# A change to a kernel

A Trainium2 kernel in Tile for eight cores. Each change is traced through the code before it is run; then its result is given, and at the end why.

## The inputs

From the reference program:

~~~python
D_MODEL = 1024
BATCH = 1
SEQ = 256
DEPTH = 2
GRID_W = 64
CTX_LEN = 256
N_MIXERS = 2
EPS = 1e-6
N_MOD = 6
M_HEADS = 8
M_DK = 64
M_DV = 128
M_CHUNK = 64
M_CONV = 3
M_F_BIAS = 3.5
H_HEADS = 8
H_DK = 128
H_DV = 128
H_CHUNK = 32
FFN_HIDDEN = 2816
N_EXPERTS = 8
TOP_K = 2
EXPERT_HIDDEN = 2816
F32 = jnp.float32
kernel_name = 'hybrid_mlstm_hgrn2_moe_dit'
_drawn_inputs = setup_float32
def setup_float32(seed: int = 0) -> dict:
    key = jax.random.key(0)
    keys = jax.random.split(key, 24)
    D = D_MODEL
    n_even = (DEPTH + 1) // 2
    n_odd = DEPTH // 2
    m_in = 2 * M_HEADS * M_DK + 2 * M_HEADS * M_DV + 4 * M_HEADS
    h_in = 3 * H_HEADS * H_DK + 2 * H_HEADS * H_DV
    def nrm(k, shape, scale):
        return jax.random.normal(k, shape, jnp.float32) * scale
    gate_offset = jnp.tile(jnp.array([0.0, M_F_BIAS, 0.0, M_F_BIAS], jnp.float32)[:, None], (1, M_HEADS))
    return {
        'x': nrm(keys[0], (BATCH, SEQ, D), 1.0),
        'c': nrm(keys[1], (BATCH, D), 1.0),
        'ctx': nrm(keys[2], (BATCH, CTX_LEN, D), 1.0),
        'c_ctx': nrm(keys[3], (D,), 1.0),
        'mod_w': nrm(keys[4], (DEPTH, D, N_MOD * D), 0.5 * D ** -0.5),
        'mod_b': nrm(keys[5], (DEPTH, N_MOD * D), 0.02),
        'norm_g': 1.0 + nrm(keys[6], (DEPTH, 4, D), 0.1),
        'm_w_in': nrm(keys[7], (n_even, D, m_in), D ** -0.5),
        'm_b_gate': gate_offset + nrm(keys[8], (n_even, 4, M_HEADS), 0.5),
        'm_w_conv': nrm(keys[9], (n_even, M_CONV, 2 * M_HEADS * M_DK), M_CONV ** -0.5),
        'm_g_head': 1.0 + nrm(keys[10], (n_even, M_HEADS * M_DV), 0.1),
        'm_w_out': nrm(keys[11], (n_even, M_HEADS * M_DV, D), (M_HEADS * M_DV) ** -0.5),
        'h_w_in': nrm(keys[12], (n_odd, D, h_in), D ** -0.5),
        'h_b_f': nrm(keys[13], (n_odd, 2, H_HEADS * H_DK), 0.1),
        'h_lb_raw': nrm(keys[14], (n_odd, 2, H_HEADS * H_DK), 1.0),
        'h_g_head': 1.0 + nrm(keys[15], (n_odd, H_HEADS * H_DV), 0.1),
        'h_w_out': nrm(keys[16], (n_odd, H_HEADS * H_DV, D), (H_HEADS * H_DV) ** -0.5),
        'f_w_gu': nrm(keys[17], (n_even, D, 2 * FFN_HIDDEN), D ** -0.5),
        'f_w_down': nrm(keys[18], (n_even, FFN_HIDDEN, D), FFN_HIDDEN ** -0.5),
        'e_w_router': nrm(keys[19], (n_odd, D, N_EXPERTS), D ** -0.5),
        'e_b_router': nrm(keys[20], (n_odd, N_EXPERTS), 0.01),
        'e_w_gu': nrm(keys[21], (n_odd, N_EXPERTS, D, 2 * EXPERT_HIDDEN), D ** -0.5),
        'e_w_down': nrm(keys[22], (n_odd, N_EXPERTS, EXPERT_HIDDEN, D), EXPERT_HIDDEN ** -0.5),
    }
def setup_float32(seed=0):
    import zlib
    import numpy as np
    out = dict(_drawn_inputs(seed))
    spreads = {}
    factors = {'h_b_f': 2.876, 'e_b_router': 8.0}
    for name, (base, spread) in spreads.items():
        noise = np.random.default_rng([zlib.crc32(name.encode()), seed]).standard_normal(out[name].shape)
        drawn = base * np.exp(spread * noise) if base else spread * noise
        out[name] = jnp.asarray(drawn.astype(out[name].dtype))
    for name, factor in factors.items():
        out[name] = (out[name] * factor).astype(out[name].dtype)
    return out
def setup_inputs():
    return {k: jnp.asarray(v).astype(jnp.bfloat16) for k, v in setup_float32(0).items()}
~~~

## The kernel

This version passes the check below. Parts that the changes do not touch are left out, as marked.

~~~python
import numpy as np
import ml_dtypes
import concourse.bass as bass
import concourse.tile as tile
from concourse import mybir
BF = mybir.dt.bfloat16
HF = mybir.dt.float16
F32 = mybir.dt.float32
U32 = mybir.dt.uint32
ACT = mybir.ActivationFunctionType
ALU = mybir.AluOpType
GROUPS = [list(range(8))]
ALL = ("core_a", "core_b", "hbm")
EPS = 1e-6
KMAP = list(range(8))
def input_shard_spec():
    return {
        "c": (None, ALL),
        "c_ctx": (ALL,),
        "mod_w": (None, ALL, None),
        "m_b_gate": (None, None, ALL),
        "m_g_head": (None, ALL),
# ... lines 23 to 30 left out
    ident = np.eye(n, dtype=np.float32)
# ... lines 32 to 56 left out
        same = (sp // (2 * h)) == blk
# ... lines 58 to 63 left out
    def perm(m):
        return m[:, pos][:, :, pos]
# ... lines 66 to 72 left out
def kernel(tc, ins, outs, dbg=None):
    nc = tc.nc
    v, sc, gp, pe, sy = nc.vector, nc.scalar, nc.gpsimd, nc.tensor, nc.sync
# ... lines 76 to 82 left out
    def dump(name, ap):
        if dbg is not None and name in dbg:
            gp.dma_start(out=dbg[name][tuple(slice(None) for _ in ap.shape)], in_=ap)
    def bcast(ap_row, n):
        return ap_row.partition_broadcast(n)
    from contextlib import ExitStack
    es = ExitStack()
    W = es.enter_context(tc.sbuf_pool(name="W", bufs=1))
    egu = [None] * 8
    O_EARLY = 56320
    O_A = 90112
    parts = W.tile([17, 12288], HF, name="parts", offset=O_EARLY)
    X = W.tile([128, 4, 1024], BF, name="X", offset=O_EARLY + 24576)
    modw = W.tile([128, 2, 6144], BF, name="modw", offset=O_A)
    mwin = W.tile([128, 8, 416], BF, name="mwin", offset=O_A + 24576)
    mwout = W.tile([128, 8, 1024], BF, name="mwout", offset=O_A + 31232)
    class Arena:
        def __init__(self, base, size):
            self.cur, self.end = base, base + size
        def tile(self, shape, dt, name, at=None):
            n = int(np.prod(shape[1:])) * mybir.dt.size(dt)
            n = (n + 31) // 32 * 32
            off = self.cur if at is None else at
            if at is None:
                self.cur += n
            assert off + n <= self.end, (name, off + n, self.end)
            return W.tile(shape, dt, name=name, offset=off)
    K = es.enter_context(tc.sbuf_pool(name="K", bufs=1))
    C1 = K.tile([128, 832], BF, name="C1")
    C3 = K.tile([128, 512], F32, name="C3")
    ident, cauf, caub, suff, sufb, ones = [C1[:, i * 128:(i + 1) * 128] for i in range(6)]
# ... lines 114 to 118 left out
    def bank(dt=F32, n=512):
        return ps.tile([128, n], dt, name="bank", tag="bank")
    def side_bank():
        return psx.tile([128, 512], F32, name="side", tag="side")
    LNEXP, SILU = "natural_log_exp_and_others", "silu_and_others"
    tab = {"load": None, "uses": []}
    def behind(inst, first):
        tc.add_manual_dep(inst.ins, first.ins.name, mybir.DependencyInfo(mybir.DependencyClass.NoSync, mybir.DependencyReason.DATA), reason="order")
    def table(name, *also):
        ld = sc.preload_act_table_set(name)
        for u in tab["uses"] + list(also) + ([tab["load"]] if tab["load"] else []):
            behind(ld, u)
        tab["load"], tab["uses"] = ld, []
    def act(out, in_, func, **kw):
        r = sc.activation(out=out, in_=in_, func=func, **kw)
        if func in (ACT.Exp, ACT.Ln, ACT.Silu, ACT.Tanh):
            behind(r, tab["load"])
            tab["uses"].append(r)
        return r
    def sigmoid(dst, src, tmp, first=None):
        a = act(tmp, src, ACT.Exp, scale=-1.0)
        if first is not None:
            behind(a, first)
        act(tmp, tmp, ACT.Ln, bias=1.0)
        act(dst, tmp, ACT.Exp, scale=-1.0)
    def keep_warm(n, *first):
        b = side_bank()
        for _ in range(n):
            m = pe.matmul(b[:], lhsT=ident, rhs=C1[:, 0:512], start=True, stop=True)
            for f in first:
                behind(m, f)
    def after(dma, ins):
        tc.add_manual_dep(dma.ins, ins.ins.name, mybir.DependencyInfo(mybir.DependencyClass.Sync, mybir.DependencyReason.DATA), reason="pace")
    silc = K.tile([128, 32], HF, name="silc")
    v.memset(silc[:], 0.0)
    epst = K.tile([128, 1], F32, name="epst")
    v.memset(epst[:], EPS)
    craw = K.tile([128, 2], BF, name="craw")
# ... lines 157 to 160 left out
    sc.dma_start(out=C1[:], in_=c1d[:, :])
# ... lines 162 to 165 left out
    gp.dma_start(out=parts[16:17, :], in_=ins["mod_b"].rearrange("a d -> (a d)").unsqueeze(0))
    ngr = K.tile([8, 1024], BF, name="ngr")
    sc.dma_start(out=ngr[:], in_=ins["norm_g"].rearrange("a b d -> (a b) d"))
    sc.dma_start(out=C3[:], in_=c3d[:, :])
    identh = K.tile([128, 128], HF, name="identh")
    v.tensor_copy(out=identh[:], in_=ident)
    gbias = K.tile([128, 1], BF, name="gbias")
    v.memset(gbias[:], 0.0)
    for i, g in enumerate((0, 2, 1, 3)):
        gp.dma_start(out=gbias[32 * i:32 * i + 1, :], in_=ins["m_b_gate"][0, g:g + 1, 0:1])
    wconv = K.tile([128, 3], BF, name="wconv")
    ghm = K.tile([128, 128], BF, name="ghm")
    ghh = K.tile([128, 128], BF, name="ghh")
    oneh = K.tile([128, 8], F32, name="oneh")
    hbf = K.tile([1, 256], BF, name="hbf")
    brt = K.tile([32, 8], BF, name="brt")
    wrt = K.tile([128, 8, 8], BF, name="wrt")
    res = K.tile([128, 8, 64], F32, name="res")
    resb = K.tile([64, 1024], BF, name="resb")
    gq = K.tile([128, 3, 256], BF, name="gq")
# ... lines 186 to 192 left out
        after(sy.dma_start(out=modw[:, 0, 2048:6144], in_=ins["mod_w"][0, :, 2048:6144]), gate)
        after(sy.dma_start(out=modw[:, 1, :], in_=ins["mod_w"][1]), gate)
        after(sy.dma_start(out=ghm[:], in_=bcast(ins["m_g_head"][0, :], 128)), gate)
        after(sy.dma_start(out=mwout[:], in_=ins["m_w_out"][0].rearrange("(k p) c -> p k c", p=128)), gate)
        after(sy.dma_start(out=resb[0:32, :], in_=ins["x"][0, bass.ds(pid * 32, 32), :]), gate)
        after(sy.dma_start(out=resb[32:64, :], in_=ins["ctx"][0, bass.ds(pid * 32, 32), :]), gate)
        for q in range(4):
            after(sy.dma_start(out=gq[q * 32:q * 32 + 32, :, :], in_=ins["norm_g"][1, 1:4, q * 256:q * 256 + 256].partition_broadcast(32)), gate)
    neghalf = K.tile([128, 4], F32, name="neghalf")
    v.memset(neghalf[:], -0.5)
    zeros = K.tile([128, 512], F32, name="zeros")
    v.memset(zeros[:], 0.0)
    onesf = K.tile([128, 128], F32, name="onesf")
    v.memset(onesf[:], 1.0)
    junk = K.tile([128, 1024], BF, name="junk")
    def allgather(dst, src, pat, **sizes):
        with tc.collective(replica_groups=GROUPS, shared_outs=[dst], sems=1) as cc:
            (r,) = cc.sems
            inc = cc.remote_dma_broadcast_einops(dst, src, remote_sem=r, repeat=pat, sizes=sizes or None)
            cc.wait_inc(r, inc, acquire=[dst])
    def alltoall(dst, src, pat, **sizes):
        with tc.collective(replica_groups=GROUPS, shared_outs=[dst], sems=1) as cc:
            (r,) = cc.sems
            inc = cc.remote_dma_broadcast_einops(dst, src, remote_sem=r, rearrange=pat, sizes=sizes or None)
            cc.wait_inc(r, inc, acquire=[dst])
    def pow_rstd(dst, src, n, scale):
        act(dst, src, ACT.Ln, scale=scale, bias=epst[0:dst.shape[0], :])
        act(dst, dst, ACT.Exp, scale=-0.5)
    sigc = K.tile([128, 2], F32, name="sigc")
    sigmoid(sigc[:], craw[:], sigc[:])
    v.tensor_tensor(out=silc[:, 0:2], in0=sigc[:], in1=craw[:], op=ALU.mult)
    pm0 = W.tile([128, 512], HF, name="pm0", offset=50176)
    pm1 = W.tile([128, 2560], HF, name="pm1", offset=51200)
    def mod_part(pm, c0, c1, act_first=None):
        n = (c1 - c0) // 2048
        first = None
# ... lines 229 to 238 left out
        with tc.collective(replica_groups=GROUPS, shared_outs=[parts[0:16, c0:c1]], sems=1) as cc:
# ... lines 240 to 242 left out
            for q in range(4):
                inc += cc.remote_dma_broadcast_einops(dst[:, :, q, :], pm[32 * q:32 * q + 2, :].rearrange("p (g f) -> p g f", f=512),
                                                      remote_sem=r, repeat="R p g f -> S (R p) g f")
            cc.wait_inc(r, inc, acquire=[parts[0:16, c0:c1]])
        return first
    mod_part(pm0, 0, 2048)
# ... lines 249 to 251 left out
    for kk in range(8):
        k = KMAP[kk]
        pe.matmul(bg[:, kk * 8:kk * 8 + 8], lhsT=ngr[:, k * 128:(k + 1) * 128], rhs=ident[0:8, 0:8], start=True, stop=True)
    ngf = K.tile([128, 8, 8], F32, name="ngf")
# ... lines 256 to 258 left out
    def mod_mm(*args, **kw):
        m = pe.matmul(*args, **kw)
        if tab.get("pe_first"):
            behind(m, tab["pe_first"])
        return m
    mod_dve = []
    def mod_feat(*specs):
# ... lines 266 to 271 left out
        for i, (layer, slab, kind, nidx) in enumerate(specs):
            t = K.tile([128, 8, 2], F32, name=f"mod{layer}{slab}")
# ... lines 274 to 285 left out
    A = Arena(0, 50176)
    junkv = A.tile([128, 1024], BF, name="junkv")
    uT = A.tile([128, 8, 512], HF, name="uT")
    ss = A.tile([128, 4], F32, name="ss")
    rs = A.tile([128, 4], F32, name="rs")
# ... lines 291 to 296 left out
    dgr = A.tile([128, 4, 128], HF, name="dgr")
    for i in range(4):
        behind(v.tensor_scalar(out=dgr[:, i], in0=ident, scalar1=rs[:, i:i + 1], scalar2=None, op0=ALU.mult), last_sc[0])
    for kk in range(8):
# ... lines 301 to 305 left out
        sc.activation(out=uT[:, kk, 0:256], in_=b[:, 0:256], func=ACT.Identity, scale=SC1[:, kk, 1:2], bias=SH1[:, kk, 1:2])
        v.tensor_scalar(out=uT[:, kk, 256:512], in0=b[:, 256:512], scalar1=SC1[:, kk, 0:1], scalar2=SH1[:, kk, 0:1], op0=ALU.mult, op1=ALU.add)
    dump("uT", uT[:])
    wg = A.tile([128, 8, 97], BF, name="wg")
# ... lines 310 to 314 left out
    gbf = A.tile([128, 1], F32, name="gbf")
    v.tensor_copy(out=gbf[:], in_=gbias[:])
    wcf = A.tile([128, 3], F32, name="wcf")
    v.tensor_copy(out=wcf[:], in_=wconv[:])
    QK = bank()
    for kk in range(8):
        pe.matmul(QK[:], lhsT=mwin[:, KMAP[kk], 0:128], rhs=uT[:, kk, :], start=(kk == 0), stop=(kk == 7))
    cv = A.tile([128, 512], F32, name="cv")
    qk = A.tile([128, 512], HF, name="qk")
# ... lines 324 to 328 left out
    G = bank()
    for kk in range(8):
# ... lines 331 to 338 left out
    gi = A.tile([33, 512], F32, name="gi")
    lf = A.tile([33, 512], F32, name="lf")
    ex = A.tile([33, 512], F32, name="ex")
    bb = A.tile([33, 512], F32, name="bb")
    mm = A.tile([33, 512], F32, name="mm")
    cc_ = A.tile([33, 512], F32, name="cc_")
    nat = A.tile([33, 512], F32, name="nat")
    def halves(ap, rev=False):
        a = ap.rearrange("p (s t) -> p s t", s=2)
        return a[:, :, ::-1] if rev else a
# ... lines 349 to 364 left out
    cols = A.tile([128, 8, 2], F32, name="cols")
# ... lines 366 to 380 left out
    sgq = A.tile([128, 512], F32, name="sgq")
    sigmoid(sgq[:], cv[:], sgq[:], gi_ins)
    v.tensor_tensor(out=qk[:], in0=cv[:], in1=sgq[:], op=ALU.mult)
    vt = A.tile([128, 4, 128], HF, name="vt")
    go = A.tile([128, 4, 128], F32, name="go")
    for i in range(0, 4, 2):
        b2 = vo[i // 2][:].rearrange("p (i f) -> p i f", i=2)
        behind(sc.copy(out=vt[:, i:i + 2], in_=b2[:, :, 0:128]), gi_ins)
# ... lines 389 to 392 left out
    kT = A.tile([64, 512], HF, name="kT")
    v.tensor_scalar(out=kT[:], in0=kb_[0:64, :], scalar1=0.125, scalar2=None, op0=ALU.mult)
    flo = A.tile([128, 4, 2], F32, name="flo")
    P = [A.tile([128, 4, 512], HF, name=f"P{d}") for d in range(2)]
# ... lines 397 to 402 left out
    S = []
# ... lines 404 to 426 left out
    gp.tensor_tensor(out=lf[:], in0=bb[:], in1=mm[:], op=ALU.add)
    columns(lf, 4, last_mask, last_p)
    act(flo[:], cols[:, 4:8, :], ACT.Exp, scale=-1.0)
    gg = A.tile([128, 4, 128], HF, name="gg")
    gp.tensor_tensor(out=gg[:], in0=go[:], in1=ghm[:].unsqueeze(1).to_broadcast([128, 4, 128]), op=ALU.mult)
    fgu = W.tile([128, 8, 704], BF, name="fgu", offset=O_A + 47616)
    fdn = W.tile([128, 3, 1024], BF, name="fdn", offset=O_A + 58880)
    hwin = W.tile([128, 8, 640], BF, name="hwin", offset=O_A + 65536)
    fg = ins["f_w_gu"][0].rearrange("(k p) c -> p k c", p=128)
    after(sy.dma_start(out=fgu[:, :, 0:352], in_=fg[:, :, bass.ds(pid * 352, 352)]), pm_first)
    after(sy.dma_start(out=fgu[:, :, 352:704], in_=fg[:, :, bass.ds(pid * 352 + 2816, 352)]), pm_first)
    after(sy.dma_start(out=fdn[:, 0:2, :], in_=ins["f_w_down"][0, 0:256, :].rearrange("(k p) c -> p k c", p=128)), pm_first)
    after(sy.dma_start(out=fdn[0:96, 2, :], in_=ins["f_w_down"][0, 256:352, :]), pm_first)
    after(sy.dma_start(out=ghh[:], in_=bcast(ins["h_g_head"][0, :], 128)), pm_first)
    after(sy.dma_start(out=oneh[:], in_=ohd[bass.ds(pid, 1), :].flatten().partition_broadcast(128)), pm_first)
    after(sy.dma_start(out=hbf[:], in_=ins["h_b_f"][0:1].rearrange("a d c -> a (d c)")), pm_first)
    after(sy.dma_start(out=brt[:], in_=bcast(ins["e_b_router"][0, :], 32)), pm_first)
    after(sy.dma_start(out=wrt[:], in_=ins["e_w_router"][0].rearrange("(k p) e -> p k e", p=128)), pm_first)
    hT = A.tile([128, 8, 64], HF, name="hT")
    den = A.tile([128, 4, 2], F32, name="den")
    hh = A.tile([128, 4, 128], F32, name="hh")
    hb = A.tile([128, 4, 128], HF, name="hb")
    hs = A.tile([128, 4], F32, name="hs")
    hr = A.tile([128, 4], F32, name="hr")
# ... lines 451 to 466 left out
    def mod_tok_quarter(slab, gqi, name, plus_one=False):
# ... lines 468 to 471 left out
        g = K.tile([128, 256], F32, name=name)
        if gqi is None:
            v.tensor_copy(out=g[:], in_=b[:, 0:256])
        elif plus_one:
            v.scalar_tensor_tensor(out=g[:], in0=b[:, 0:256], scalar=1.0, in1=gq[:, gqi, :], op0=ALU.add, op1=ALU.mult)
        else:
            v.tensor_tensor(out=g[:], in0=b[:, 0:256], in1=gq[:, gqi, :], op=ALU.mult)
        return g
    tb = bank(BF)
    for kk in range(8):
        mod_mm(tb[:, kk * 64:kk * 64 + 64], lhsT=resb[:, kk * 128:kk * 128 + 128], rhs=ident[0:64, 0:64], is_transpose=True, start=True, stop=True)
    mod_dve.append(v.tensor_copy(out=res[:].rearrange("p a b -> p (a b)"), in_=tb[:]))
    sc.activation(out=den[:].rearrange("p a b -> p (a b)"), in_=denb[:, 0:8], func=ACT.Abs)
    v.tensor_tensor(out=den[:], in0=den[:], in1=flo[:], op=ALU.max)
    v.reciprocal(out=den[:], in_=den[:])
    for t in range(4):
        c0 = (t % 2) * 256
        num = nums[t // 2]
        sc.activation(out=hh[:, t], in_=num[:, c0:c0 + 128], func=ACT.Copy, scale=den[:, t, 0:1])
        v.scalar_tensor_tensor(out=hh[:, t], in0=num[:, c0 + 128:c0 + 256], scalar=den[:, t, 1:2], in1=hh[:, t], op0=ALU.mult, op1=ALU.add)
        if t < 2:
            sc.activation(out=junk[:, 0:128], in_=hh[:, t], func=ACT.Square, accum_out=hs[:, t:t + 1])
        else:
            v.scalar_tensor_tensor(out=junkv[:, 0:128], in0=hh[:, t], scalar=1.0, in1=hh[:, t], op0=ALU.mult, op1=ALU.mult, accum_out=hs[:, t:t + 1])
    pow_rstd(hr[:], hs[:], 4, 1.0 / 128)
    for t in range(4):
# ... lines 498 to 500 left out
        mod_dve.clear()
        last_tr = pe.transpose(hTb[:, t * 128:(t + 1) * 128], hb[:, t], identh)
    sc.copy(out=hT[:, :, 32:64], in_=hTb[:, 0:256].rearrange("p (s j) -> p s j", s=8))
    v.tensor_copy(out=hT[:, :, 0:32], in_=hTb[:, 256:512].rearrange("p (s j) -> p s j", s=8))
    dump("cols", cols[:]); dump("hh", hh[:])
    hall = K.tile([128, 8, 64], HF, name="hall")
    keep_warm(6, last_tr)
    alltoall(hall[:], hT[:], "R p S f -> S p R f")
    st = K.tile([128, 8], F32, name="st")
    uTl = K.tile([128, 8, 64], HF, name="uTl")
    tmp = K.tile([128, 512], F32, name="tmp")
    sqt = K.tile([128, 512], BF, name="sqt")
    rT = K.tile([128, 64], F32, name="rT")
    def rms(src, n, mat):
        sc.activation(out=junk[:, 0:n], in_=src, func=ACT.Square, accum_out=st[:, 0:1])
        b = bank()
        pe.matmul(b[:, 0:1], lhsT=mat, rhs=st[:, 0:1], start=True, stop=True)
        pow_rstd(st[:, 1:2], b[:, 0:1], 1, 1.0)
        return st[:, 1:2]
    def residual(dst, y, gate, n, mat):
        r = rms(y, n, mat)
        v.scalar_tensor_tensor(out=tmp[:, 0:n], in0=y, scalar=r, in1=gate, op0=ALU.mult, op1=ALU.mult)
        v.tensor_tensor(out=dst, in0=dst, in1=tmp[:, 0:n], op=ALU.add)
    def rms_T(src):
        sc.activation(out=sqt[:], in_=src, func=ACT.Square)
        b = bank()
        for kk in range(8):
            rms_mm[0] = pe.matmul(b[:, 0:64], lhsT=ones, rhs=sqt[:, kk * 64:kk * 64 + 64], start=(kk == 0), stop=(kk == 7))
        pow_rstd(rT[:], b[:, 0:64], 64, 1.0 / 1024)
        return rT[:].unsqueeze(1).to_broadcast([128, 8, 64])
    rms_mm = [None]
    tok = lambda ap: ap.rearrange("p (k t) -> p k t", t=64)
    grp = lambda ap: ap.rearrange("p (a l) -> p a l", l=32)
    gbc = lambda t, k0=0, k1=8: t[:, k0:k1, :].rearrange("p k g -> p (k g)").unsqueeze(2).to_broadcast([128, 2 * (k1 - k0), 32])
    resf = res[:].rearrange("p a b -> p (a b)")
    def residual_T(y, gate):
        v.tensor_tensor(out=grp(tmp[:]), in0=grp(y), in1=gbc(gate), op=ALU.mult)
        r = rms_T(y)
        v.tensor_tensor(out=tok(tmp[:]), in0=tok(tmp[:]), in1=r, op=ALU.mult)
        v.tensor_tensor(out=resf, in0=resf, in1=tmp[:], op=ALU.add)
    def send_uT(SH, SC, dst):
        r = rms_T(resf)
        tab["pe_first"] = rms_mm[0]
        v.tensor_tensor(out=grp(tmp[:]), in0=grp(resf), in1=gbc(SC), op=ALU.mult)
        with tc.collective(replica_groups=GROUPS, shared_outs=[d[:] for d in dst], sems=2) as cc:
            incs = []
            for h in range(2):
                hs_ = slice(h * 256, h * 256 + 256)
                v.tensor_tensor(out=tok(tmp[:, hs_]), in0=tok(tmp[:, hs_]), in1=rT[:].unsqueeze(1).to_broadcast([128, 4, 64]), op=ALU.mult)
                u_ = uTl[:, 4 * h:4 * h + 4, :]
                v.tensor_tensor(out=u_.rearrange("p k (g l) -> p (k g) l", g=2), in0=grp(tmp[:, hs_]), in1=gbc(SH, 4 * h, 4 * h + 4), op=ALU.add)
                incs.append(cc.remote_dma_broadcast_einops(dst[h][:], u_, remote_sem=cc.sems[h], repeat="R p k f -> S p R k f"))
            for h in range(2):
                cc.wait_inc(cc.sems[h], incs[h], acquire=[dst[h][:]])
# ... lines 555 to 561 left out
    for i, base in enumerate((2048, 3072, 1024, 4096, 0)):
        after(sy.dma_start(out=hwin[:, :, i * 128:(i + 1) * 128], in_=hw[:, :, bass.ds(pid * 128 + base, 128)]), yfirst)
    residual_T(y[:], GT0a)
    dump("res1", resf)
    B = Arena(0, 56320)
    U2 = [B.tile([128, 8, 4, 64], HF, name=f"U2{h}") for h in range(2)]
# ... lines 568 to 574 left out
    aT = B.tile([128, 3, 512], HF, name="aT")
    ffn_first = None
    sg = B.tile([128, 3, 512], HF, name="sg")
    for m in range(3):
        msz = 128 if m < 2 else 96
        bgt, bup = bank(), bank()
        for h in range(2):
            for (b, off) in ((bgt, 0), (bup, 352)):
                for kk in range(4 * h, 4 * h + 4):
                    ffn_mm = pe.matmul(b[0:msz, :], lhsT=fgu[:, kk, off + m * 128:off + m * 128 + msz], rhs=U2[h][:, :, kk % 4, :], start=(kk == 0), stop=(kk == 7))
                    ffn_first = ffn_first or ffn_mm
        act(sg[0:msz, m], bgt[0:msz, :], ACT.Silu)
        v.tensor_tensor(out=aT[0:msz, m], in0=sg[0:msz, m], in1=bup[0:msz, :], op=ALU.mult)
    table(LNEXP)
    Yp = [B.tile([128, 8, 4, 64], HF, name=f"Yp{h}") for h in range(2)]
    D = [B.tile([128, 8, 256], HF, name=f"D{h}") for h in range(2)]
    with tc.collective(replica_groups=GROUPS, shared_outs=[d[:] for d in D], sems=2) as cc:
        incs = []
        for h in range(2):
            for f4 in range(4):
                b = bank()
                ft = 4 * h + f4
                for m in range(3):
                    msz = 128 if m < 2 else 96
                    pe.matmul(b[:], lhsT=fdn[0:msz, m, ft * 128:ft * 128 + 128], rhs=aT[0:msz, m, :], start=(m == 0), stop=(m == 2))
                (v.tensor_copy if ft % 2 else sc.copy)(out=Yp[h][:, :, f4, :], in_=tok(b[:]))
            incs.append(cc.remote_dma_broadcast_einops(D[h][:], Yp[h][:].rearrange("p s a l -> p s (a l)"), remote_sem=cc.sems[h], rearrange="R p S f -> S p R f"))
        for h in range(2):
            cc.wait_inc(cc.sems[h], incs[h], acquire=[D[h][:]])
    y = bank()
    for h in range(2):
        for r in range(8):
            pe.matmul(y[:, h * 256:h * 256 + 256], lhsT=ident, rhs=D[h][:, r, :], start=(r == 0), stop=(r == 7))
    residual_T(y[:], GT0b)
    dump("res2", resf)
    U3 = [W.tile([128, 8, 4, 64], HF, name=f"U3{h}", offset=O_A + 4096 * h) for h in range(2)]
    send_uT(SH3, SC3, U3)
    resq = K.tile([128, 256], F32, name="resq")
# ... lines 613 to 618 left out
    C2 = K.tile([128, 4096], BF, name="C2")
    after(sy.dma_start(out=C2[:], in_=c2d[:, :]), ffn_first)
    def load_egu(k, gate=None):
        egu[k] = W.tile([128, 5632], BF, name=f"egu{k}", offset=11264 * k)
        d = sy.dma_start(out=egu[k][:], in_=ins["e_w_gu"][0, 0, k * 128:(k + 1) * 128, :])
        if gate is not None:
            after(d, gate)
    for k in (5, 6, 7):
        load_egu(k, ffn_first)
    Mc = [C2[:, 0:1152], C2[:, 1152:2304]]
    mk = [C2[:, 2304:3200], C2[:, 3200:4096]]
    HP = Arena(O_A + 28672, 8192)
    H = Arena(O_A + 36864, 8192)
    H2 = Arena(O_A + 61440, 4096)
    Us = W.tile([128, 4, 8, 128], HF, name="Us", offset=O_A + 8192)
    for h in range(2):
        for i, eng in enumerate((gp.tensor_copy, sc.copy, v.tensor_copy, v.tensor_copy)):
            src = U3[h][:, 4 * i:4 * i + 4, :, 32:64] if i < 2 else U3[h][:, i - 2::2, :, 0:32]
            u3_first = eng(out=Us[:, i, 4 * h:4 * h + 4].rearrange("p k (s l) -> p k s l", l=32), in_=src.rearrange("p s k l -> p k s l"))
    load_egu(0, u3_first)
    hwout = W.tile([128, 8, 1024], BF, name="hwout", offset=O_A + 45056)
    load_hwout = sy.dma_start(out=hwout[:], in_=ins["h_w_out"][0].rearrange("(k p) c -> p k c", p=128))
    after(load_hwout, u3_first)
    for k in (1, 2, 3, 4):
        load_egu(k, u3_first)
    xf = W.tile([128, 4, 256], F32, name="xf", offset=O_A + 16384)
    vh = H.tile([128, 4, 128], HF, name="vh")
    gh = H.tile([128, 2, 128], F32, name="gh")
    for i in range(4):
        b = bank()
        n = 384 if i < 2 else 512
        for kk in range(8):
            pe.matmul(b[:, 0:n], lhsT=Us[:, i, kk], rhs=hwin[:, KMAP[kk], 0:n], start=(kk == 0), stop=False, skip_group_check=True)
        pe.matmul(b[:, 0:256], lhsT=C1[0:1, 640:768], rhs=hbf[:], start=False, stop=True, skip_group_check=True)
        sc.copy(out=xf[:, i], in_=b[:, 0:256])
        v.tensor_copy(out=vh[:, i], in_=b[:, 256:384])
        if i >= 2:
            sigmoid(gh[:, i - 2], b[:, 384:512], gh[:, i - 2])
    qTb = bank()
    for i in range(2):
        for kk in range(8):
            pe.matmul(qTb[:, i * 128:(i + 1) * 128], lhsT=hwin[:, KMAP[kk], 512:640], rhs=Us[:, 2 + i, kk], start=(kk == 0), stop=(kk == 7))
    qT = H.tile([128, 2, 128], HF, name="qT")
    v.tensor_copy(out=qT[:].rearrange("p a b -> p (a b)"), in_=qTb[:, 0:256])
    ggh = H.tile([128, 2, 128], F32, name="ggh")
    v.tensor_tensor(out=ggh[:], in0=gh[:], in1=ghh[:].unsqueeze(1).to_broadcast([128, 2, 128]), op=ALU.mult)
    exh = W.tile([128, 4, 256], F32, name="exh", offset=O_A + 20480)
    lfb = H.tile([128, 4, 256], HF, name="lfb")
    lkb = W.tile([128, 4, 256], F32, name="lkb", offset=O_A + 24576)
    lkh = H.tile([128, 2, 256], HF, name="lkh")
    ktm = H.tile([128, 2, 256], HF, name="ktm")
    act(exh[:], xf[:], ACT.Abs)
    act(exh[:], exh[:], ACT.Exp, scale=-1.0)
    act(exh[:], exh[:], ACT.Ln, bias=1.0)
    v.scalar_tensor_tensor(out=exh[:], in0=xf[:], scalar=0.0, in1=exh[:], op0=ALU.min, op1=ALU.subtract)
    v.tensor_copy(out=lfb[:], in_=exh[:])
    v.tensor_tensor(out=lkb[:], in0=exh[:], in1=xf[:], op=ALU.subtract)
    v.tensor_copy(out=lkh[:], in_=lkb[:, 0:2])
    act(ktm[:], lkb[:, 2:4], ACT.Exp)
    kTb = bank(HF, 512)
    for i in range(2):
        for d in range(2):
            pe.transpose(kTb[:, (i * 2 + d) * 128:(i * 2 + d + 1) * 128], ktm[:, i, d * 128:(d + 1) * 128], identh)
    kTh = H2.tile([128, 2, 2, 128], HF, name="kTh")
    v.tensor_copy(out=kTh[:].rearrange("p a b c -> p (a b c)"), in_=kTb[:])
    St = []
    for d in range(2):
        b = bank()
        suf = suff if d == 0 else sufb
        far, near = (0, 1) if d == 0 else (1, 0)
        ds_ = slice(d * 128, d * 128 + 128)
        pe.matmul(b[:, 0:128], lhsT=suf, rhs=lfb[:, near, ds_], start=True, stop=False)
        pe.matmul(b[:, 0:128], lhsT=ident, rhs=lkh[:, near, ds_], start=False, stop=True)
        pe.matmul(b[:, 128:256], lhsT=suf, rhs=lfb[:, far, ds_], start=True, stop=False)
        pe.matmul(b[:, 128:256], lhsT=ones, rhs=lfb[:, near, ds_], start=False, stop=False)
        pe.matmul(b[:, 128:256], lhsT=ident, rhs=lkh[:, far, ds_], start=False, stop=True)
        ke = H2.tile([128, 256], HF, name=f"ke{d}")
        act(ke[:], b[:, 0:256], ACT.Exp)
        b2 = bank()
        pe.matmul(b2[:, 0:128], lhsT=ke[:, 0:128], rhs=vh[:, near, :], start=True, stop=False)
        pe.matmul(b2[:, 0:128], lhsT=ke[:, 128:256], rhs=vh[:, far, :], start=False, stop=True)
        s_ = H2.tile([128, 2, 128], HF, name=f"s_{d}")
        v.tensor_copy(out=s_[:, 0], in_=b2[:, 0:128])
        St.append((s_, b2))
    E = [[None, None], [None, None]]
    QE = [[None, None], [None, None]]
    KE = [[None, None], [None, None]]
    for d in range(2):
        for i in ((0, 1) if d == 0 else (1, 0)):
            e = W.tile([128, 9, 128], HF, name=f"e{d}{i}", offset=O_A + 16384 + 2304 * (2 * d + i))
            ef = e[:].rearrange("p a b -> p (a b)")
            lhs = lfb[:, 2 + i, d * 128:(d + 1) * 128]
            for c0 in range(0, 1152, 512):
                n = min(512, 1152 - c0)
                b = bank()
                pe.matmul(b[:, 0:n], lhsT=lhs, rhs=Mc[d][:, c0:c0 + n], start=True, stop=True)
                act(ef[:, c0:c0 + n], b[:, 0:n], ACT.Exp)
            qe = W.tile([128, 8, 128], HF, name=f"qe{d}{i}", offset=O_A + 2048 * (2 * d + i))
            ke = W.tile([128, 8, 128], HF, name=f"kE{d}{i}", offset=O_A + 8192 + 2048 * (2 * d + i))
            v.tensor_tensor(out=qe[:], in0=e[:, 0:8], in1=qT[:, i].unsqueeze(1).to_broadcast([128, 8, 128]), op=ALU.mult)
            v.tensor_tensor(out=ke[:], in0=e[:, 1:9], in1=kTh[:, i, d].unsqueeze(1).to_broadcast([128, 8, 128]), op=ALU.mult)
            E[d][i], QE[d][i], KE[d][i] = e, qe, ke
    Pm = [[None, None], [None, None]]
    dgP = []
    for i in range(2):
        b = bank()
        for d in range(2):
            pe.matmul(b[:, 0:128], lhsT=kTh[:, i, d], rhs=qT[:, i], start=(d == 0), stop=(d == 1))
        p = H2.tile([128, 128], HF, name=f"dg{i}")
        v.tensor_tensor(out=p[:], in0=b[:, 0:128], in1=ident, op=ALU.mult)
        dgP.append(p)
    for d in range(2):
        first, second = (0, 1) if d == 0 else (1, 0)
        for i in (first, second):
            p = HP.tile([128, 8, 128], HF, name=f"p{d}{i}")
            b1, b2 = bank(), bank()
            for lv in range(7):
                b = b1 if lv < 4 else b2
                pe.matmul(b[:, (lv % 4) * 128:(lv % 4 + 1) * 128], lhsT=KE[d][i][:, lv], rhs=QE[d][i][:, lv + 1], start=True, stop=True)
            if i == second:
                pe.matmul(b2[:, 384:512], lhsT=KE[d][first][:, 7], rhs=QE[d][i][:, 0], start=True, stop=True)
            pf = p[:].rearrange("p a b -> p (a b)")
            v.tensor_tensor(out=pf[:, 0:512], in0=b1[:], in1=mk[d][:, 0:512], op=ALU.mult)
            v.tensor_tensor(out=pf[:, 512:896], in0=b2[:, 0:384], in1=mk[d][:, 512:896], op=ALU.mult)
            if i == second:
                sc.copy(out=p[:, 7], in_=b2[:, 384:512])
            Pm[d][i] = p
        s_, sb = St[d]
        last = 127 if d == 0 else 0
        v.tensor_scalar(out=s_[:, 1], in0=sb[:, 0:128], scalar1=E[d][first][:, 0, last:last + 1], scalar2=None, op0=ALU.mult)
    hq = H2.tile([128, 2, 128], HF, name="hq")
    ho = K.tile([128, 2, 128], F32, name="ho")
    hs1 = K.tile([128, 2], F32, name="hs1")
    hr1 = K.tile([128, 2], F32, name="hr1")
    hT1 = K.tile([128, 8, 32], HF, name="hT1")
    for i in range(2):
        ob = bank()
        pe.matmul(ob[:, 0:128], lhsT=dgP[i][:], rhs=vh[:, 2 + i], start=True, stop=False)
        for d in range(2):
            first = 0 if d == 0 else 1
            for lv in range(7):
                pe.matmul(ob[:, 0:128], lhsT=Pm[d][i][:, lv], rhs=vh[:, 2 + i], start=False, stop=False)
            if i != first:
                pe.matmul(ob[:, 0:128], lhsT=Pm[d][i][:, 7], rhs=vh[:, 2 + first], start=False, stop=False)
            pe.matmul(ob[:, 0:128], lhsT=QE[d][i][:, 0], rhs=St[d][0][:, 0 if i == first else 1], start=False, stop=(d == 1))
        sc.activation(out=junk[:, 0:128], in_=ob[:, 0:128], func=ACT.Square, accum_out=hs1[:, i:i + 1])
        v.tensor_copy(out=ho[:, i], in_=ob[:, 0:128])
    dump("ho", ho[:])
    pow_rstd(hr1[:], hs1[:], 2, 1.0 / 128)
    hb1 = bank(HF, 512)
    for i in range(2):
        v.scalar_tensor_tensor(out=hq[:, i], in0=ho[:, i], scalar=hr1[:, i:i + 1], in1=ggh[:, i], op0=ALU.mult, op1=ALU.mult)
        pe.transpose(hb1[:, i * 128:(i + 1) * 128], hq[:, i], identh)
        v.tensor_copy(out=hT1[:, i::2, :], in_=hb1[:, i * 128:(i + 1) * 128].rearrange("p (r l) -> p r l", r=4))
    hall1 = K.tile([128, 8, 32], HF, name="hall1")
    alltoall(hall1[:], hT1[:], "R p S f -> S p R f")
    y = bank()
    for q in range(4):
        for r in range(8):
            pe.matmul(y[q * 32:q * 32 + 32, 0:256], lhsT=hall1[:, r, :], rhs=hwout[:, r, q * 256:q * 256 + 256],
                      start=(r == 0), stop=(r == 7), tile_position=(0, q * 32))
# ... lines 780 to 782 left out
    F = Arena(O_A + 45056, 30720)
    u2f = F.tile([128, 256], F32, name="u2f")
    u2b = F.tile([128, 256], HF, name="u2b")
    v.scalar_tensor_tensor(out=u2f[:], in0=resq[:], scalar=r, in1=msc2[:], op0=ALU.mult, op1=ALU.mult)
    v.tensor_tensor(out=u2f[:], in0=u2f[:], in1=msh2[:], op=ALU.add)
    sc.copy(out=u2b[:], in_=u2f[:])
    O_TT = F.cur
    T = F.tile([128, 8, 256], HF, name="T")
    allgather(T[:], u2b[:], "R (m q) f -> S (R q) m f", m=8)
    wrf = F.tile([128, 8, 8], F32, name="wrf")
    v.tensor_copy(out=wrf[:], in_=wrt[:])
    u2t = F.tile([128, 2, 128], F32, name="u2t")
# ... lines 795 to 802 left out
    lg = F.tile([32, 8], F32, name="lg")
    mx = F.tile([32, 8], F32, name="mx")
    ix = F.tile([32, 8], U32, name="ix")
    ixf = F.tile([32, 8], F32, name="ixf")
    cw_ = F.tile([32, 4], F32, name="cw_")
    oh = F.tile([32, 2, 8], F32, name="oh")
    cmb = F.tile([32, 8], F32, name="cmb")
    v.tensor_tensor(out=lg[:], in0=lb[0:32, 0:8], in1=brt[:], op=ALU.add)
    v.max(out=mx[:], in_=lg[:])
    v.max_index(out=ix[:], in_max=mx[:], in_values=lg[:])
    v.tensor_copy(out=ixf[:], in_=ix[:])
    v.tensor_tensor(out=cw_[:, 0:1], in0=mx[:, 1:2], in1=mx[:, 0:1], op=ALU.subtract)
    act(cw_[:, 1:2], cw_[:, 0:1], ACT.Exp)
    table(SILU)
    v.tensor_scalar(out=cw_[:, 2:3], in0=cw_[:, 1:2], scalar1=1.0, scalar2=None, op0=ALU.add)
    v.reciprocal(out=cw_[:, 2:3], in_=cw_[:, 2:3])
    v.tensor_tensor(out=cw_[:, 3:4], in0=cw_[:, 1:2], in1=cw_[:, 2:3], op=ALU.mult)
    for n in range(2):
        v.tensor_scalar(out=oh[:, n], in0=iota[0:32, 0:8], scalar1=ixf[:, n:n + 1], scalar2=cw_[:, 2 + n:3 + n], op0=ALU.is_equal, op1=ALU.mult)
    v.tensor_tensor(out=cmb[:], in0=oh[:, 0], in1=oh[:, 1], op=ALU.add)
    dump("cmb", cmb[:])
    cw = F.tile([128, 2, 8], F32, name="cw")
    allgather(cw[:], cmb[:], "R (a q) e -> S (R q) a e", a=2)
    wsel = F.tile([128, 2, 8], F32, name="wsel")
    we = F.tile([128, 2], F32, name="we")
    me = F.tile([128, 2], F32, name="me")
    meb = F.tile([128, 2], BF, name="meb")
    v.tensor_tensor(out=wsel[:], in0=cw[:], in1=oneh[:].unsqueeze(1).to_broadcast([128, 2, 8]), op=ALU.mult)
    v.tensor_reduce(out=we[:], in_=wsel[:], axis=mybir.AxisListType.X, op=ALU.add)
    v.tensor_scalar(out=me[:], in0=we[:], scalar1=0.0, scalar2=None, op0=ALU.is_gt)
    v.tensor_copy(out=meb[:], in_=me[:])
    pb = bank()
    pe.matmul(pb[:, 0:2], lhsT=sufb, rhs=meb[:], start=True, stop=False, skip_group_check=True)
    pe.matmul(pb[:, 1:2], lhsT=ones, rhs=meb[:, 0:1], start=False, stop=True, skip_group_check=True)
    pe.matmul(pb[:, 4:5], lhsT=ones, rhs=meb[:, 0:1], start=True, stop=False, skip_group_check=True)
    pe.matmul(pb[:, 4:5], lhsT=ones, rhs=meb[:, 1:2], start=False, stop=True, skip_group_check=True)
    pos = F.tile([128, 8], F32, name="pos")
    v.tensor_copy(out=pos[:, 0:2], in_=pb[:, 0:2])
    v.tensor_copy(out=pos[:, 4:5], in_=pb[:, 4:5])
    v.tensor_scalar(out=pos[:, 2:4], in0=pos[:, 0:2], scalar1=-128.0, scalar2=None, op0=ALU.add)
    cnt_i = F.tile([1, 1], mybir.dt.int32, name="cnt_i")
    v.tensor_copy(out=cnt_i[:], in_=pos[0:1, 4:5])
    Yq = F.tile([128, 4, 2, 256], HF, name="Yq")
    sls = [F.tile([128, 512], HF, name=f"sl{i}") for i in range(2)]
    O_AH = 0
    edn = W.tile([128, 22, 1024], BF, name="edn", offset=O_A)
    def expert(batch):
        Gs = F.tile([128, 2, 128], HF, name="Gs")
        for a in range(2):
            gs_ins = v.tensor_scalar(out=Gs[:, a], in0=iota, scalar1=pos[:, 2 * batch + a:2 * batch + a + 1], scalar2=me[:, a:a + 1], op0=ALU.is_equal, op1=ALU.mult)
        GT = F.tile([128, 2, 128], HF, name="GT")
# ... lines 854 to 856 left out
        ug = F.tile([128, 8, 128], HF, name="ug")
        gb = [bank(), bank()]
        for k in range(8):
            for a in range(2):
                pe.matmul(gb[k // 4][:, (k % 4) * 128:(k % 4 + 1) * 128], lhsT=T[:, (k // 2) * 2 + a, (k % 2) * 128:(k % 2 + 1) * 128], rhs=Gs[:, a], start=(a == 0), stop=(a == 1))
        sc.copy(out=ug[:, 0:4].rearrange("p a b -> p (a b)"), in_=gb[0][:])
        v.tensor_copy(out=ug[:, 4:8].rearrange("p a b -> p (a b)"), in_=gb[1][:])
        gtb = bank(HF, 512)
        for a in range(2):
            pe.transpose(gtb[:, a * 128:(a + 1) * 128], Gs[:, a], identh)
        v.tensor_copy(out=GT[:].rearrange("p a b -> p (a b)"), in_=gtb[:, 0:256])
        yb = [bank(), bank()]
        nonlocal O_AH
        O_AH = F.cur
        ah = F.tile([128, 22, 128], HF, name="ah")
        for m0 in range(0, 22, 4):
            nm_ = min(4, 22 - m0)
            b1, b2 = bank(), bank()
            for m in range(m0, m0 + nm_):
                for (b, off) in ((b1, 0), (b2, 2816)):
                    for k in range(8):
                        pe.matmul(b[:, (m - m0) * 128:(m - m0 + 1) * 128], lhsT=egu[k][:, off + m * 128:off + (m + 1) * 128], rhs=ug[:, k], start=(k == 0), stop=(k == 7))
            n = nm_ * 128
            sl = sls[(m0 // 4) % 2]
            act(sl[:, 0:n], b1[:, 0:n], ACT.Silu)
            v.tensor_tensor(out=ah[:, m0:m0 + nm_].rearrange("p a b -> p (a b)"), in0=sl[:, 0:n], in1=b2[:, 0:n], op=ALU.mult)
        for m in range(22):
            for half in range(2):
                pe.matmul(yb[half][:], lhsT=ah[:, m], rhs=edn[:, m, half * 512:half * 512 + 512], start=(m == 0), stop=(m == 21))
        ye = F.tile([128, 1024], HF, name="ye")
        sc.copy(out=ye[:, 0:512], in_=yb[0][:])
        v.tensor_copy(out=ye[:, 512:1024], in_=yb[1][:])
        for half in range(2):
            for a in range(2):
# ... lines 891 to 894 left out
                if batch:
                    v.scalar_tensor_tensor(out=dst, in0=src, scalar=we[:, a:a + 1], in1=dst, op0=ALU.mult, op1=ALU.add)
                elif a:
                    v.tensor_scalar(out=dst, in0=src, scalar1=we[:, a:a + 1], scalar2=None, op0=ALU.mult)
                else:
                    sc.activation(out=dst, in_=src, func=ACT.Copy, scale=we[:, a:a + 1])
    expert(0)
    table(LNEXP)
    D1 = F.tile([128, 8, 256], HF, name="D1", at=O_AH)
    alltoall(D1[:], Yq[:].rearrange("p g a f -> p (g a) f"), "R (S q) m f -> S (m q) R f")
    y = bank()
    for r in range(8):
        pe.matmul(y[:, 0:256], lhsT=ident, rhs=D1[:, r, :], start=(r == 0), stop=(r == 7))
    residual(resq[:], y[:, 0:256], gt1b[:], 256, quad)
    fo = F.tile([128, 256], BF, name="fo")
    v.tensor_copy(out=fo[:], in_=resq[:])
    fin = F.tile([128, 8, 256], BF, name="fin", at=O_TT)
    allgather(fin[:], fo[:], "R p f -> S p R f")
    for q in range(4):
        (sy if q % 2 else sc).dma_start(out=out[0].rearrange("(R l) d -> l R d", l=32)[:, :, q * 256:q * 256 + 256], in_=fin[q * 32:q * 32 + 32])
    es.close()
~~~

## The check

Each version is built for the chip and then run in the instruction-level simulator with its race detector on. The run must end, and the outputs must be finite and agree with the reference within bounds. A version can fail by a data race, a semaphore race, a deadlock, NaN or inf, wrong values, a read of memory that it has not written, or a refusal by the build. The simulator fills memory that was never written with NaN and refuses most reads of bytes that still belong to an earlier tile. Tile gives a tile its slot at its first write; tiles of one tag take their slots in the order in which the code first writes them, while other ready work may be reordered; a deadlock over slots is found when the kernel is built.

## Change 1, to the kernel above

~~~diff
--- before.py
+++ after.py
@@ -639,48 +639,74 @@
     hwout = W.tile([128, 8, 1024], BF, name="hwout", offset=O_A + 45056)
     load_hwout = sy.dma_start(out=hwout[:], in_=ins["h_w_out"][0].rearrange("(k p) c -> p k c", p=128))
     after(load_hwout, u3_first)
-    for k in (1, 2, 3, 4):
+    for k in (1, 2):
         load_egu(k, u3_first)
-    xf = W.tile([128, 4, 256], F32, name="xf", offset=O_A + 16384)
     vh = H.tile([128, 4, 128], HF, name="vh")
     gh = H.tile([128, 2, 128], F32, name="gh")
-    for i in range(4):
+    lfb = H.tile([128, 4, 256], HF, name="lfb")
+    nlk = H.tile([128, 2, 256], HF, name="nlk")
+    ktm = H.tile([128, 2, 256], HF, name="ktm")
+    qT = H.tile([128, 2, 128], HF, name="qT")
+    ggh = H.tile([128, 2, 128], F32, name="ggh")
+    kTh = H2.tile([128, 2, 2, 128], HF, name="kTh")
+    nident = K.tile([128, 128], BF, name="nident")
+    gp.tensor_scalar(out=nident[:], in0=ident, scalar1=-1.0, scalar2=None, op0=ALU.mult)
+    O_Q, O_K = 33792, 41984
+    ex4 = W.tile([128, 4, 256], F32, name="ex4", offset=50176)
+    def project(i):
         b = bank()
         n = 384 if i < 2 else 512
         for kk in range(8):
-            pe.matmul(b[:, 0:n], lhsT=Us[:, i, kk], rhs=hwin[:, KMAP[kk], 0:n], start=(kk == 0), stop=False, skip_group_check=True)
+            pe.matmul(b[:, 0:n], lhsT=Us[:, i, kk], rhs=hwin[:, kk, 0:n], start=(kk == 0), stop=False, skip_group_check=True)
         pe.matmul(b[:, 0:256], lhsT=C1[0:1, 640:768], rhs=hbf[:], start=False, stop=True, skip_group_check=True)
-        sc.copy(out=xf[:, i], in_=b[:, 0:256])
+        act(ex4[:, i], b[:, 0:256], ACT.Abs)
+        act(ex4[:, i], ex4[:, i], ACT.Exp, scale=-1.0)
+        act(ex4[:, i], ex4[:, i], ACT.Ln, bias=1.0)
+        v.scalar_tensor_tensor(out=lfb[:, i], in0=b[:, 0:256], scalar=0.0, in1=ex4[:, i], op0=ALU.min, op1=ALU.subtract)
+        if i < 2:
+            v.scalar_tensor_tensor(out=nlk[:, i], in0=b[:, 0:256], scalar=0.0, in1=ex4[:, i], op0=ALU.max, op1=ALU.add)
+            sc.copy(out=vh[:, i], in_=b[:, 256:384])
+            return
+        v.scalar_tensor_tensor(out=ex4[:, i], in0=b[:, 0:256], scalar=0.0, in1=ex4[:, i], op0=ALU.max, op1=ALU.add)
+        act(ktm[:, i - 2], ex4[:, i], ACT.Exp, scale=-1.0)
         v.tensor_copy(out=vh[:, i], in_=b[:, 256:384])
-        if i >= 2:
-            sigmoid(gh[:, i - 2], b[:, 384:512], gh[:, i - 2])
+        act(gh[:, i - 2], b[:, 384:512], ACT.Exp, scale=-1.0)
+    project(2)
     qTb = bank()
     for i in range(2):
         for kk in range(8):
-            pe.matmul(qTb[:, i * 128:(i + 1) * 128], lhsT=hwin[:, KMAP[kk], 512:640], rhs=Us[:, 2 + i, kk], start=(kk == 0), stop=(kk == 7))
-    qT = H.tile([128, 2, 128], HF, name="qT")
+            pe.matmul(qTb[:, i * 128:(i + 1) * 128], lhsT=hwin[:, kk, 512:640], rhs=Us[:, 2 + i, kk], start=(kk == 0), stop=(kk == 7))
     v.tensor_copy(out=qT[:].rearrange("p a b -> p (a b)"), in_=qTb[:, 0:256])
-    ggh = H.tile([128, 2, 128], F32, name="ggh")
-    v.tensor_tensor(out=ggh[:], in0=gh[:], in1=ghh[:].unsqueeze(1).to_broadcast([128, 2, 128]), op=ALU.mult)
-    exh = W.tile([128, 4, 256], F32, name="exh", offset=O_A + 20480)
-    lfb = H.tile([128, 4, 256], HF, name="lfb")
-    lkb = W.tile([128, 4, 256], F32, name="lkb", offset=O_A + 24576)
-    lkh = H.tile([128, 2, 256], HF, name="lkh")
-    ktm = H.tile([128, 2, 256], HF, name="ktm")
-    act(exh[:], xf[:], ACT.Abs)
-    act(exh[:], exh[:], ACT.Exp, scale=-1.0)
-    act(exh[:], exh[:], ACT.Ln, bias=1.0)
-    v.scalar_tensor_tensor(out=exh[:], in0=xf[:], scalar=0.0, in1=exh[:], op0=ALU.min, op1=ALU.subtract)
-    v.tensor_copy(out=lfb[:], in_=exh[:])
-    v.tensor_tensor(out=lkb[:], in0=exh[:], in1=xf[:], op=ALU.subtract)
-    v.tensor_copy(out=lkh[:], in_=lkb[:, 0:2])
-    act(ktm[:], lkb[:, 2:4], ACT.Exp)
-    kTb = bank(HF, 512)
+    project(3)
+    E = [[None, None], [None, None]]
+    QE = [[None, None], [None, None]]
+    KE = [[None, None], [None, None]]
+    def levels(d, i):
+        e = W.tile([128, 9, 128], HF, name=f"e{d}{i}", offset=O_A + 16384 + 2304 * (2 * d + i))
+        ef = e[:].rearrange("p a b -> p (a b)")
+        lhs = lfb[:, 2 + i, d * 128:(d + 1) * 128]
+        for c0 in range(0, 1152, 512):
+            n = min(512, 1152 - c0)
+            b = bank()
+            pe.matmul(b[:, 0:n], lhsT=lhs, rhs=Mc[d][:, c0:c0 + n], start=True, stop=True)
+            act(ef[:, c0:c0 + n], b[:, 0:n], ACT.Exp)
+        qe = W.tile([128, 8, 128], HF, name=f"qe{d}{i}", offset=O_Q + 2048 * (2 * d + i))
+        ke = W.tile([128, 8, 128], HF, name=f"kE{d}{i}", offset=O_K + 2048 * (2 * d + i))
+        v.tensor_tensor(out=qe[:], in0=e[:, 0:8], in1=qT[:, i].unsqueeze(1).to_broadcast([128, 8, 128]), op=ALU.mult)
+        v.tensor_tensor(out=ke[:], in0=e[:, 1:9], in1=kTh[:, i, d].unsqueeze(1).to_broadcast([128, 8, 128]), op=ALU.mult)
+        E[d][i], QE[d][i], KE[d][i] = e, qe, ke
     for i in range(2):
+        kTb = bank(HF, 512)
         for d in range(2):
-            pe.transpose(kTb[:, (i * 2 + d) * 128:(i * 2 + d + 1) * 128], ktm[:, i, d * 128:(d + 1) * 128], identh)
-    kTh = H2.tile([128, 2, 2, 128], HF, name="kTh")
-    v.tensor_copy(out=kTh[:].rearrange("p a b c -> p (a b c)"), in_=kTb[:])
+            pe.transpose(kTb[:, d * 128:(d + 1) * 128], ktm[:, i, d * 128:(d + 1) * 128], identh)
+        sc.copy(out=kTh[:, i].rearrange("p b c -> p (b c)"), in_=kTb[:, 0:256])
+        for d in range(2):
+            levels(d, i)
+    project(0)
+    project(1)
+    act(gh[:], gh[:], ACT.Ln, bias=1.0)
+    act(gh[:], gh[:], ACT.Exp, scale=-1.0)
+    gp.tensor_tensor(out=ggh[:], in0=gh[:], in1=ghh[:].unsqueeze(1).to_broadcast([128, 2, 128]), op=ALU.mult)
     St = []
     for d in range(2):
         b = bank()
@@ -688,36 +714,21 @@
         far, near = (0, 1) if d == 0 else (1, 0)
         ds_ = slice(d * 128, d * 128 + 128)
         pe.matmul(b[:, 0:128], lhsT=suf, rhs=lfb[:, near, ds_], start=True, stop=False)
-        pe.matmul(b[:, 0:128], lhsT=ident, rhs=lkh[:, near, ds_], start=False, stop=True)
+        pe.matmul(b[:, 0:128], lhsT=nident[:], rhs=nlk[:, near, ds_], start=False, stop=True)
         pe.matmul(b[:, 128:256], lhsT=suf, rhs=lfb[:, far, ds_], start=True, stop=False)
         pe.matmul(b[:, 128:256], lhsT=ones, rhs=lfb[:, near, ds_], start=False, stop=False)
-        pe.matmul(b[:, 128:256], lhsT=ident, rhs=lkh[:, far, ds_], start=False, stop=True)
+        pe.matmul(b[:, 128:256], lhsT=nident[:], rhs=nlk[:, far, ds_], start=False, stop=True)
         ke = H2.tile([128, 256], HF, name=f"ke{d}")
         act(ke[:], b[:, 0:256], ACT.Exp)
         b2 = bank()
         pe.matmul(b2[:, 0:128], lhsT=ke[:, 0:128], rhs=vh[:, near, :], start=True, stop=False)
         pe.matmul(b2[:, 0:128], lhsT=ke[:, 128:256], rhs=vh[:, far, :], start=False, stop=True)
         s_ = H2.tile([128, 2, 128], HF, name=f"s_{d}")
-        v.tensor_copy(out=s_[:, 0], in_=b2[:, 0:128])
-        St.append((s_, b2))
-    E = [[None, None], [None, None]]
-    QE = [[None, None], [None, None]]
-    KE = [[None, None], [None, None]]
-    for d in range(2):
-        for i in ((0, 1) if d == 0 else (1, 0)):
-            e = W.tile([128, 9, 128], HF, name=f"e{d}{i}", offset=O_A + 16384 + 2304 * (2 * d + i))
-            ef = e[:].rearrange("p a b -> p (a b)")
-            lhs = lfb[:, 2 + i, d * 128:(d + 1) * 128]
-            for c0 in range(0, 1152, 512):
-                n = min(512, 1152 - c0)
-                b = bank()
-                pe.matmul(b[:, 0:n], lhsT=lhs, rhs=Mc[d][:, c0:c0 + n], start=True, stop=True)
-                act(ef[:, c0:c0 + n], b[:, 0:n], ACT.Exp)
-            qe = W.tile([128, 8, 128], HF, name=f"qe{d}{i}", offset=O_A + 2048 * (2 * d + i))
-            ke = W.tile([128, 8, 128], HF, name=f"kE{d}{i}", offset=O_A + 8192 + 2048 * (2 * d + i))
-            v.tensor_tensor(out=qe[:], in0=e[:, 0:8], in1=qT[:, i].unsqueeze(1).to_broadcast([128, 8, 128]), op=ALU.mult)
-            v.tensor_tensor(out=ke[:], in0=e[:, 1:9], in1=kTh[:, i, d].unsqueeze(1).to_broadcast([128, 8, 128]), op=ALU.mult)
-            E[d][i], QE[d][i], KE[d][i] = e, qe, ke
+        sc.copy(out=s_[:, 0], in_=b2[:, 0:128])
+        first = 0 if d == 0 else 1
+        last = 127 if d == 0 else 0
+        v.tensor_scalar(out=s_[:, 1], in0=b2[:, 0:128], scalar1=E[d][first][:, 0, last:last + 1], scalar2=None, op0=ALU.mult)
+        St.append(s_)
     Pm = [[None, None], [None, None]]
     dgP = []
     for i in range(2):
@@ -743,9 +754,6 @@
             if i == second:
                 sc.copy(out=p[:, 7], in_=b2[:, 384:512])
             Pm[d][i] = p
-        s_, sb = St[d]
-        last = 127 if d == 0 else 0
-        v.tensor_scalar(out=s_[:, 1], in0=sb[:, 0:128], scalar1=E[d][first][:, 0, last:last + 1], scalar2=None, op0=ALU.mult)
     hq = H2.tile([128, 2, 128], HF, name="hq")
     ho = K.tile([128, 2, 128], F32, name="ho")
     hs1 = K.tile([128, 2], F32, name="hs1")
@@ -760,7 +768,7 @@
                 pe.matmul(ob[:, 0:128], lhsT=Pm[d][i][:, lv], rhs=vh[:, 2 + i], start=False, stop=False)
             if i != first:
                 pe.matmul(ob[:, 0:128], lhsT=Pm[d][i][:, 7], rhs=vh[:, 2 + first], start=False, stop=False)
-            pe.matmul(ob[:, 0:128], lhsT=QE[d][i][:, 0], rhs=St[d][0][:, 0 if i == first else 1], start=False, stop=(d == 1))
+            pe.matmul(ob[:, 0:128], lhsT=QE[d][i][:, 0], rhs=St[d][:, 0 if i == first else 1], start=False, stop=(d == 1))
         sc.activation(out=junk[:, 0:128], in_=ob[:, 0:128], func=ACT.Square, accum_out=hs1[:, i:i + 1])
         v.tensor_copy(out=ho[:, i], in_=ob[:, 0:128])
     dump("ho", ho[:])
@@ -770,6 +778,8 @@
         v.scalar_tensor_tensor(out=hq[:, i], in0=ho[:, i], scalar=hr1[:, i:i + 1], in1=ggh[:, i], op0=ALU.mult, op1=ALU.mult)
         pe.transpose(hb1[:, i * 128:(i + 1) * 128], hq[:, i], identh)
         v.tensor_copy(out=hT1[:, i::2, :], in_=hb1[:, i * 128:(i + 1) * 128].rearrange("p (r l) -> p r l", r=4))
+    for k in (3, 4):
+        load_egu(k)
     hall1 = K.tile([128, 8, 32], HF, name="hall1")
     alltoall(hall1[:], hT1[:], "R p S f -> S p R f")
     y = bank()
~~~

### Trace

1. Hunks in order.
 - The egu loop shrinks to k = 1, 2. `xf` goes.
 - H tiles (`vh`, `gh`, `lfb`, `nlk`, `ktm`, `qT`, `ggh`) and H2's `kTh` are declared first. Among the new names are `nident` (K, 256 B) and `ex4` (W, 50176).
 - The projection loop becomes `project(i)`, called 2, 3, 0, 1. `exh`, `lkb` and `lkh` go, and `KMAP[kk]` becomes `kk`.
 - The level loop becomes `levels(d, i)`, with `qe` at 33792+ and `kE` at 41984+. `kTb` becomes one bank per i.
 - `St` uses `nident`/`nlk`, computes `s_[:, 1]` at once and stores only `s_`. The later scaling goes, and the output matmul indexes `St[d][:, ...]`.
 - `load_egu(3)` and `load_egu(4)` move after `hT1`, with no gate.

2. Bytes of the egu slots. `offset=11264 * k` gives egu1 11264–22528, egu2 22528–33792, egu3 33792–45056 and egu4 45056–56320. The four qe tiles are 8·128·2 = 2048 B each, 33792–41984. The four kE tiles are 41984–50176. ex4 is 4·256·4 = 4096 B, 50176–54272. Nothing touches egu0–2, and egu5 starts at 56320. The three ranges meet each other end to end without overlap.

3. Earlier owners of 33792–56320 are A tiles (to 50176), `pm0` and `pm1` (from 50176), and possibly B tiles. B's printed tiles sum to U2 8192 + aT 3072 + sg 3072 + Yp 8192 + D 8192 = 30720; lines 568–574 are left out and may add more. The last printed readers of those tiles stand in the code before `U3` is sent. The first writes of ex4 and qe need `Us`, hence `U3`. No printed read of an old tile follows.

4. Arena sums. H: 1024 (vh) + 1024 (gh) + 2048 (lfb) + 1024 (nlk) + 1024 (ktm) + 512 (qT) + 1024 (ggh) = 7680 of 8192. H2: kTh 1024, ke0/ke1 1024, s_0/s_1 1024, dg0/dg1 512, hq 512 = 4096 of 4096, and the assert is `off + n <= self.end`, so it holds. K grows by only 256 B, and its total cannot be formed from the printed lines.

5. E tiles sit at O_A+16384 with 2304 B each, ending at O_A+25600. `Us` ends at O_A+16384 and HP begins at O_A+28672. They no longer overlay xf, exh and lkb, which are gone. Us and U3 are no longer overlaid by qe and kE; `project(0)` and `project(1)`, which now run after the levels, read live Us bytes. Had the tiles stayed in their old places, kE at O_A+8192 would have shared bytes with Us[:, 0] and had to wait for its release. The move to `O_Q, O_K` avoids that.

6. Arithmetic of `project`. ex4 = ln(1+exp(-|x|)), so lfb = min(x,0) − ex4 = log sigmoid(x). The old lk = lf − x = −(max(x,0) + ex4). `op0=ALU.max, op1=ALU.add` gives nlk = −lk. In St, `lhsT=nident[:]` is −I, so the product adds lk as before; −1 is exact in bf16. For i = 2, 3, `ktm[:, i - 2]` = exp(−nlk) = exp(lk). In that branch lfb reads ex4 before ex4 is overwritten in place, and the overwrite keeps element positions; Tile orders the two by their access.

7. Trips. project(2): n = 512, lfb[:,2], ktm[:,0], vh[:,2], gh[:,0]. project(3): the index-3/1 counterparts. project(0) and project(1): n = 384, lfb[:,0..1], nlk[:,0..1], vh[:,0..1], then `return`. Between them, levels(d,0) reads lfb[:,2] and levels(d,1) reads lfb[:,3], both written. qTb needs Us[:,2..3] and hwin columns 512:640, both present, and qT precedes the levels. `gh[:]` is finished by Ln with bias 1 and Exp with scale −1 after both halves hold exp(−g): sigmoid. `KMAP` is `list(range(8))`, so dropping it changes no index.

8. kTh: for i = 0 the transposes fill columns 0–255 as d·128, and `kTh[:, i].rearrange("p b c -> p (b c)")` has 256 columns. Before, column (i·2+d)·128 went to [i][d]; the layout is the same. The transpose output is fp16 like ktm and identh. levels(d,0) reads kTh[:,0,d] after that copy.

9. St: does `E[d][first]` exist, with the same first? All four `levels` calls precede. first is 0 for d = 0 and 1 for d = 1, as in the later loop, and last is 127 or 0. `s_[:, 1]` uses b2, as sb did. The output matmul takes `St[d][:, 0 if i == first else 1]`, and `St.append(s_)` makes that a tile slice. The index matches.

10. Engine legality. gp touches ident/nident and gh/ghh/ggh, all SBUF; GpSimd's ban on PSUM, stated by the Trainium skill's page on PSUM, is kept. Each new VectorE form has one PSUM input (`b`) and one SBUF input (`ex4`). ACT reads PSUM and writes SBUF. ACT and VectorE both read the same bank `b`: that would be a collision if unordered, but Tile serializes same-bank accesses of two engines within a tensor. Likewise b2 is read by `sc.copy` and `v.tensor_scalar`.

11. Bank slots. Could a bank be held while its release needs a later bank? project's b is freed by ACT/VectorE work fed only by itself and ex4. qTb is freed by the qT copy, kTb by `sc.copy`, and a level bank by its Exp. b2 was formerly held through the Pm loop and is now freed within St, needing e tiles from earlier banks. No cycle forms.

12. Activation tables. Every new Exp/Ln goes through `act`, behind the `table(LNEXP)` load, and enters `tab["uses"]`, which `table(SILU)` stays behind. Abs is not gated, but the replaced line also used it.

13. The moved loads. egu3 overlaps qe, kE00 and kE01 (41984–46080). egu4 overlaps kE01, the later kE tiles and ex4. Their last readers are the Pm and ob matmuls (`QE[d][i][:, 0]`) and ACT/VectorE, all above the loads in the code. Tile's release of an earlier tile depends on all its accessors, so the DMA write waits for them; this covers the race.

14. Could the ungated DMA take the bytes first, ahead of qe, leaving qe to wait for egu3's release after `expert`, which itself needs qe's results? `after` no longer holds the load back. Against this, the passing code overlays fixed offsets where the second owner's claim needs no local data from the first: `D1` at O_AH over `ah`, and `fin` at O_TT over `T`, both remotely written. If free bytes alone decided, those could be claimed early too. That points to program order for overlapping fixed tiles, though the printed lines do not prove it. The residue is risk D.

15. Do sy's later DMAs hang behind egu3/egu4? Those wait for local matmuls ending in hT1's inputs, and no printed input of these matmuls comes from a later sy DMA. `expert` reads egu[3] and egu[4] after both names are set.

16. Weighing: values, layouts, sums and operands all close. The riskiest access is the ungated write of egu3/egu4 over qe, kE and ex4; it closes on the position of `for k in (3, 4): load_egu(k)` after the last reader, with release on all accessors. A slot deadlock found at build is the main alternative. The forecast is a pass.

Verdict before the run: it passes the check (chance of passing: 76 in 100).

### Result

The version passed the check.

## Why change 1 passed

A near version deadlocked:

~~~text
concourse.bass_interp.DeadlockException: Deadlock detected!
Tile wrf_1422 (needed by I-1423, InstTensorCopy from kernel.py::801) is waiting for a slot of tag 'offset=140800 bytes=256 bufs=1 align_bytes=32' of pool 'W' (bufs=1); live tiles on the bytes of that tag's free slots: hwout_1042.
Tile ex4_1062 (needed by I-1073, InstActivation from kernel.py::133) is waiting for a slot of tag 'offset=50176 bytes=4096 bufs=1 align_bytes=32' of pool 'W' (bufs=1); live tiles on the bytes of that tag's free slots: egu4_1050.
If tiles on the same bytes must be live at the same time, give one of them other bytes, for example with offset= or a larger ring window.
[cut]
~~~

From that version to this one (the hunks that bear on the fault; one other is left out):

~~~diff
--- before.py
+++ after.py
@@ -640,5 +640,5 @@
     load_hwout = sy.dma_start(out=hwout[:], in_=ins["h_w_out"][0].rearrange("(k p) c -> p k c", p=128))
     after(load_hwout, u3_first)
-    for k in (1, 2, 3, 4):
+    for k in (1, 2):
         load_egu(k, u3_first)
     vh = H.tile([128, 4, 128], HF, name="vh")
@@ -779,4 +779,6 @@
         pe.transpose(hb1[:, i * 128:(i + 1) * 128], hq[:, i], identh)
         v.tensor_copy(out=hT1[:, i::2, :], in_=hb1[:, i * 128:(i + 1) * 128].rearrange("p (r l) -> p r l", r=4))
+    for k in (3, 4):
+        load_egu(k)
     hall1 = K.tile([128, 8, 32], HF, name="hall1")
     alltoall(hall1[:], hT1[:], "R p S f -> S p R f")
~~~

The riskiest place is the overlay on bytes 33792 to 56320. `qe`, `kE` and `ex4` now live where egu3 (33792–45056) and egu4 (45056–56320) are later loaded. The version holds because `load_egu(3)` and `load_egu(4)` stand after the last reader of those tiles, the `QE[d][i][:, 0]` matmuls. The egu tiles therefore claim their bytes after the projection tiles have been claimed, used and released.

The near version kept `for k in (1, 2, 3, 4)` with `load_egu(k, u3_first)` ahead of the projection. Its message shows the result: `ex4_1062` at offset 50176, needed by an activation, waits on live `egu4_1050`. egu4 covers 45056–56320, so it covers all 4096 bytes of ex4. egu4 is released only after `expert` reads it, and `expert` depends on the output of the projection, so the wait closes on itself. The stalled `wrf_1422` behind `hwout_1042` is likely a consequence: `hwout` is read by the matmul that needs `hall1`, further down the same chain.

One other differing hunk is left out of the diff above, and nothing in the printed part of the message points to it. That a deadlock over slots is found when the kernel is built is stated in the check; the message names the waiting and the live tiles.

On a chip. No chip run of this version is shown, and a pass in the simulator leaves that open.

The trace in hindsight. The forecast was right. Steps 2, 13 and 14 decided it: egu3 and egu4 share bytes with qe, kE and ex4, and the loads stand after the last readers.

The range 41984–46080 in step 13 is that of kE00 and kE01 themselves, not of their overlap with egu3. egu3 ends at 45056, so it covers kE00 (41984–44032) and only the first 1024 bytes of kE01 (44032–46080).

Step 14 stayed a guess about claim order, argued from `D1` and `fin`. The pass settles its doubt for these loads, and the near version shows the opposite order deadlocking. Steps 3 and 4 left B's size and K's total open; the pass settles that they fit.

To carry over. When temporaries are moved onto the fixed bytes of a weight tile that is loaded ahead, check that the load stands in the code after the first writes of the temporaries, because a load placed before them holds those bytes until its own consumer, which may depend on the temporaries.
